# A change to a kernel

A Trainium2 kernel in raw Bass. Each change is traced through the code before it is run; then its result is given, and at the end why.

## The inputs

From the reference program:

~~~python
D_MODEL = 1024
BATCH = 1
SEQ = 512
DEPTH = 1
CHUNK = 64
Q_BLOCK = 128
N_MEM = 256
MIX_WIDTH = D_MODEL
FOX_WIDTH = MIX_WIDTH // 2
HGRN_WIDTH = MIX_WIDTH - FOX_WIDTH
FOX_HEAD_DIM = 64
FOX_HEADS = FOX_WIDTH // FOX_HEAD_DIM
HGRN_KEY_DIM = 128
HGRN_HEADS = HGRN_WIDTH // HGRN_KEY_DIM
HGRN_VAL_DIM = HGRN_WIDTH // HGRN_HEADS
X_HEADS = 4
X_HEAD_DIM = D_MODEL // X_HEADS
D_FF = 4 * D_MODEL
EPS = 1e-6
SPLITS = (FOX_WIDTH, FOX_WIDTH, FOX_WIDTH, FOX_HEADS, HGRN_WIDTH, HGRN_WIDTH, HGRN_WIDTH, HGRN_WIDTH)
IN_COLS = sum(SPLITS)
CONV_CH = D_MODEL
CONV_K = 31
D_INNER = 2 * D_MODEL
HEAD_DIM = 64
N_HEADS = D_INNER // HEAD_DIM
N_GROUPS = 8
HEADS_PER_GROUP = N_HEADS // N_GROUPS
D_STATE = 128
SSM_CONV_K = 4
XBC_CH = D_INNER + 2 * N_GROUPS * D_STATE
FFN_HIDDEN = ((8 * D_MODEL // 3 + 255) // 256) * 256
RMS_EPS = 1e-6
LN_EPS = 1e-5
OFF_Z = 2 * CONV_CH
OFF_XBC = OFF_Z + D_INNER
OFF_DT = OFF_XBC + XBC_CH
OFF_GATE = OFF_DT + N_HEADS
def setup_inputs(seed=0):
    out = dict(first_inputs(seed))
    for name, value in second_inputs(seed + 1).items():
        if name != "x":
            out[name + "_2"] = value
    return out
def setup_inputs(seed=0):
    import zlib
    import numpy as np
    out = dict(_drawn_inputs(seed))
    spreads = {}
    factors = {'hgrn_lb_logits': 7.492,
     'hgrn_norm_g': 4.696,
     'norm_x_g': 8.0,
     'norm_mem_g': 8.0,
     'gate_b_2': 8.0,
     'glu_b_2': 5.726,
     'conv_dw_b_2': 3.191,
     'conv_ln_b_2': 6.3,
     'conv_pw_b_2': 3.911,
     'ssm_conv_b_2': 2.914,
     'norm_ff_g': 8.0}
    for name, (base, spread) in spreads.items():
        noise = np.random.default_rng([zlib.crc32(name.encode()), seed]).standard_normal(out[name].shape)
        drawn = base * np.exp(spread * noise) if base else spread * noise
        out[name] = jnp.asarray(drawn.astype(out[name].dtype))
    for name, factor in factors.items():
        out[name] = (out[name] * factor).astype(out[name].dtype)
    return out
~~~

## The kernel

This version passes the check below. Parts that the changes do not touch are left out, as marked.

~~~python
from contextlib import ExitStack
import concourse.bass as bass
from concourse import mybir
import numpy as np
P = 128
S = 512
D = 1024
KT = D // P
TT = S // P
NMEM = 256
MT = NMEM // P
EPS = 1e-6
# ... lines 13 to 17 left out
FD = 64
# ... lines 19 to 21 left out
CONV_K = 31
SK = 4
GROUPS = 8
HPG = 4
NSH = GROUPS * HPG
FF2 = 2816
# ... lines 28 to 34 stand in the diff
I32 = mybir.dt.int32
ALU = mybir.AluOpType
ACT = mybir.ActivationFunctionType
AX_X = mybir.AxisListType.X
def stream():
    at, out = {}, []
    def add(name, items):
        at[name] = len(out)
# ... lines 43 to 55 left out
                 [("w1", KT * c + t) for t in range(KT)] + [("w2", t, c) for t in range(KT)]])
    add("dt", [("dt", 0)])
    add("glu", [x for t in range(KT) for x in (("val", t), ("glu", t))])
# ... lines 59 to 65 stand in the diff
    add("gconv", [("gconv", t) for t in range(KT)])
    add("pw", [("pw", t) for t in range(KT)])
    add("w_out2", [("w_out2", t) for t in range(KT)])
    f = 0
    for c, n in enumerate(CHUNK2):
        add(f"gu{c}", [x for t in range(n) for x in (("gate", f + t), ("up", f + t))])
# ... lines 72 to 76 left out
AT, STREAM = stream()
# ... lines 78 to 111 left out
ARENA = 15366
# ... lines 113 to 116 left out
def block_kernel(nc, xT, memT, weights, weights6, vectors, consts, scratch, spill, outT):
    with ExitStack() as ctx:
# ... lines 119 to 121 left out
        def sem(name):
            if name not in sems:
                sems[name] = ctx.enter_context(nc.semaphore(name))
            return sems[name]
# ... lines 126 to 137 left out
        std = sb("std", [P, S])
        sq = sb("sq", [P, 2, S])
        xt = sb("xt", [P, 2, S])
        small = sb("small", [P, 256])
        arena = sb("arena", [P, ARENA])
# ... lines 143 to 145 left out
        def carve(base, at, *shape):
            n = int(np.prod(shape))
            a = base[:, at[0]:at[0] + n]
            at[0] += n
            assert at[0] <= (ARENA if base is arena else 2 * KT * S), at[0]
            if len(shape) == 2:
                return a.rearrange("p (a b) -> p a b", a=shape[0])
            if len(shape) == 3:
                return a.rearrange("p (a b c) -> p a b c", a=shape[0], b=shape[1])
            return a
        bank = [ctx.enter_context(nc.psum_tensor(f"bank{s}", [P, S], F32)) for s in range(4)]
        work = [ctx.enter_context(nc.psum_tensor(f"work{s}", [P, S], F32)) for s in range(4)]
        def V(name, t=0, n=1):
            return vec[:, VOFF[name] + t:VOFF[name] + t + n]
        def C(name, t=0):
            return cst[:, COFF[name] + t * P:COFF[name] + (t + 1) * P]
        ones, ident, tri = C("ones"), C("ident"), C("tri")
# ... lines 163 to 169 left out
        at = [0]
# ... lines 171 to 176 left out
        at = [0]
# ... lines 178 to 180 left out
        at = [r1]
        fPT = carve(arena, at, 2, S)
        at = [r1 + HG * S]
        memk, memv = carve(arena, at, KT * NMEM), carve(arena, at, MT, D)
        at = [r4]
        fS = carve(arena, at, 4, S)
        at = [r1 + 2 * S]
        nfb = carve(arena, at, 2, S)
        at = [0]
        xqf, xP = carve(arena, at, KT * S), carve(arena, at, 4, NMEM)
        at = [r1]
        xPT = carve(arena, at, 2, MT, S)
        at = [0]
        VW = S + CONV_K - 1
        vpad = carve(arena, at, KT, VW)
        r5 = at[0]
        rawp = carve(arena, at, 2, S + SK - 1)
        xf = carve(arena, at, 4, S)
        xdt, xde, btok = carve(arena, at, TT, 2 * P), carve(arena, at, 3, 2 * P), carve(arena, at, 3, P)
        zs2 = carve(arena, at, 2, 2, S)
        cbm, Ab, Mm = carve(arena, at, S), carve(arena, at, 2, S), carve(arena, at, 2, S)
        Ss, acs = carve(arena, at, 3, P), carve(arena, at, S)
        staged = reset
        lev = cst[:, COFF["lev"]:COFF["lev"] + 2 * S]
# ... lines 205 to 211 stand in the diff
        def cv(t):
            return vpad[:, t, 0:S]
# ... lines 214 to 220 stand in the diff
        bank_free = [sem(f"bank_free{s}") for s in range(4)]
        wk_done = [sem(f"wk_done{s}") for s in range(4)]
        wk_free = [sem(f"wk_free{s}") for s in range(4)]
        x_ready, h_upd, sq_done, ssum_rdy = sem("x_ready"), sem("h_upd"), sem("sq_done"), sem("ssum_rdy")
# ... lines 225 to 237 left out
        uses, used = {}, [0] * 4
        def wait_full(eng, key):
            b, n = uses[key]
            eng.wait_ge(wk_done[b], n + 1)
            return work[b]
        def free(ins, key):
            ins.then_inc(wk_free[uses[key][0]], 1)
        def wait_read(eng, key):
            b, n = uses[key]
            eng.wait_ge(wk_free[b], n + 1)
        block = ctx.enter_context(nc.Block())
        @block.tensor
        def _(pe):
            mm, turn = nc.tensor.matmul, nc.tensor.transpose
            def strip(j, X, kts=range(KT), xn=None, i=None, per=4, w=S):
# ... lines 253 to 256 left out
                for n, k in enumerate(kts):
                    if xn is not None:
                        pe.wait_ge(x_ready, val(xn[n] + 1, i, KT))
# ... lines 260 to 262 left out
                    last = mm(bank[s][:, 0:w], lo, tile(X[0], k, w), start=False, stop=(n == len(kts) - 1))
                last.then_inc(strip_done, 1)
            def tiles_from(name, n=KT):
                return [XN[name] + k for k in range(n)]
            def work_bank(key, b):
                uses[key] = (b, used[b])
                if used[b]:
                    pe.wait_ge(wk_free[b], used[b])
                used[b] += 1
                return work[b]
            def norm(k, b=3):
                w = work_bank(("norm", k), b)
                pe.wait_ge(ssum_rdy, k + 1)
                mm(w[:, :], ones, ssum[:, :], start=True, stop=True).then_inc(wk_done[b], 1)
            def turn_tile(key, b, src, n=TT):
                w = work_bank(key, b)
                for c in range(n):
                    last = turn(w[:, c * P:(c + 1) * P], src[:, c * P:(c + 1) * P], ident)
                last.then_inc(wk_done[b], 1)
# ... lines 282 to 298 left out
            for t in range(HG):
                for l in range(LEVELS):
# ... lines 301 to 312 left out
                    for c in range(TT):
                        last = mm(w[:, c * P:(c + 1) * P], a[:, c * P:(c + 1) * P], b[:, c * P:(c + 1) * P],
                                  start=True, stop=True)
                    last.then_inc(wk_done[l % 2], 1)
# ... lines 317 to 321 left out
                for c in range(3):
                    last = mm(w[:, c * P:(c + 1) * P], hkt[:, c, :], hgi[:, c, t * P:(t + 1) * P],
                              start=True, stop=True)
                last.then_inc(wk_done[3], 1)
# ... lines 326 to 328 left out
                for c in range(TT):
                    last = mm(w[:, c * P:(c + 1) * P], hgi[:, c, t * P:(t + 1) * P], hattn[:, c * P:(c + 1) * P],
                              start=True, stop=(c == 0))
                    if c:
                        last = mm(w[:, c * P:(c + 1) * P], hS[:, c - 1, :], hZ[:, 2, c * P:(c + 1) * P],
                                  start=False, stop=True)
                last.then_inc(wk_done[2], 1)
                w = work_bank(("hn", t), 3)
                wait_read(pe, ("ho", t))
                mm(w[:, :], ones, sq[:, t % 2, :], start=True, stop=True).then_inc(wk_done[3], 1)
            def nf(hd):
# ... lines 340 to 342 left out
                mm(w[:, :], ident[0:FH, hd:hd + 1].broadcast_to([FH, P]), fneg[0:FH, :], start=True,
                   stop=True).then_inc(wk_done[2], 1)
            def fox_scores(u):
                hd, i = u // TT, u % TT
# ... lines 347 to 350 left out
                mm(w[:, i * P:(i + 1) * P], ident_bf[:, :], neg_bf[:, :], start=False, stop=True)\
                    .then_inc(wk_done[u % 2], 1)
            def fox_out(u):
                hd, i = u // TT, u % TT
# ... lines 355 to 358 left out
                for c in range(i + 1):
                    last = mm(work[3][po:po + FD, i * P:(i + 1) * P], fv[:, c, hd * FD:(hd + 1) * FD],
                              fPT[:, u % 2, c * P:(c + 1) * P], start=(c == 0), stop=(c == i))
                if u % 8 == 7:
                    last.then_inc(wk_done[3], 1)
# ... lines 364 to 395 left out
            def x_scores(u):
# ... lines 397 to 400 left out
                for c in range(2):
                    k = 2 * a + c
                    last = mm(w[:, 0:NMEM], xqf[:, k * S + i * P:k * S + (i + 1) * P],
                              memk[:, k * NMEM:(k + 1) * NMEM], start=(c == 0), stop=(c == 1))
                last.then_inc(wk_done[u % 2], 1)
            def x_out(k):
# ... lines 407 to 409 left out
                for c in range(MT):
                    last = mm(w[:, :], memv[:, c, k * P:(k + 1) * P], xPT[:, a % 2, c, :],
                              start=(c == 0), stop=(c == MT - 1))
                last.then_inc(wk_done[3], 1)
# ... lines 414 to 445 left out
            w = work_bank("dacs", 2)
            pe.wait_ge(sem("s_acs"), 1)
            for c in range(TT):
                turn(w[:, c * NSH:(c + 1) * NSH], xt[0:NSH, 1, c * P:(c + 1) * P], ident[0:NSH, 0:NSH])
# ... lines 450 to 455 stand in the diff
                    pe.wait_ge(sem("g_xf"), 4 * g + q + 1)
                    turn_tile(("x", g, q), q, x[q])
                pe.wait_ge(sem("g_xf"), 4 * g + 4)
                turn_tile(("b", g), 2, x[2], 3)
                w = work_bank(("cb", g), 3)
                for c in range(TT):
# ... lines 462 to 518 stand in the diff
                    norm(NORM["conv"])
                if n == 5:
# ... lines 521 to 528 left out
            for c, nt in enumerate(CHUNK2):
                if c == 0:
                    for n in range(2 * nt):
                        strip(AT["gu0"] + n, XA, xn=tiles_from("ffn") if n == 0 else None)
# ... lines 533 to 542 left out
        def _(sp):
# ... lines 544 to 565 left out
        def _(pool):
            def low(j):
# ... lines 568 to 616 stand in the diff
                pool.drain().then_inc(h_upd, 1)
            lows(AT["gu0"] + 4, NS)
        @block.scalar
        def _(act):
            act_ = nc.scalar.activation
            def high(j, i=None, per=4):
                act.wait_ge(raw_ready[j % 2], val(16 * (j // 2 + 1), i, 8 * per))
                act_(wh[j % 4][:, :], raw[j % 2][:, :], ACT.Copy)
                act_(wl[j % 4][:, :], raw[j % 2][:, :], ACT.Copy, scale=-1.0).then_inc(w_neg, 1)
            def step(j, i=None, per=4, last=False):
                if j + 4 < NS and not last:
                    act.wait_ge(strip_done, val(j + 1, i, per))
                    high(j + 4, i, per)
            def square(src, t, k, w=S):
                act.wait_ge(h_upd, k + 1)
                act_(sq[:, t % 2, 0:w], src, ACT.Square).then_inc(sq_done, 1)
            def high_tile(src, g, t, k, w=S):
                act.wait_ge(h_upd, k + 1)
                act_(tile(XA[0], t, w), src, ACT.Identity, scale=g).then_inc(hi_done, 1)
                act_(sq[:, t % 2, 0:w], src, ACT.Square).then_inc(sq_done, 1)
# ... lines 637 to 639 left out
            def eps_ap(e):
                return cst[:, COFF["eps"] + (0 if e == EPS else 1):COFF["eps"] + (0 if e == EPS else 1) + 1]
# ... lines 642 to 650 left out
            act_(neg_bf[:, :], C("neg"), ACT.Copy).then_inc(const_rdy, 1)
            root(NORM["in"])
            act.wait_ge(sem("lb_sub"), 1)
            act_(s_tmp[:, 4:12], s_tmp[:, 4:12], ACT.Exp).then_inc(sem("lb_exp"), 1)
# ... lines 655 to 657 left out
            for n in range(3 * HG):
                step(AT["hgrn"] + n)
                t = n % 4
                if n < 4:
                    act.wait_ge(sem("hg_raw"), n + 1)
                    act_(tile(hb, t), tile(hkk, t), ACT.Sigmoid)
                    act_(tile(hkk, t), tile(hkk, t), ACT.Sigmoid, scale=-1.0).then_inc(sem("hg_sig"), 1)
# ... lines 665 to 682 left out
            def level_exps(t, l):
# ... lines 684 to 687 left out
                act_(e[:, :, half:], e[:, :, half:], ACT.Exp).then_inc(sem("h_e"), 1)
            for t in range(HG):
                if t == 0:
                    level_exps(t, 1)
                for l in range(1, LEVELS):
# ... lines 693 to 702 left out
                    if t == 2 and l == 5:
                        act.wait_ge(sem("f_abs"), 1)
                        act_(xt[0:FH, 0, :], xt[0:FH, 0, :], ACT.Exp, scale=-1.0).then_inc(sem("f_exp"), 1)
# ... lines 706 to 709 left out
                act_(hE[:, 0, :], hE[:, 0, :], ACT.Exp).then_inc(sem("h_eb"), 1)
                act.wait_ge(sem("h_z"), 7 * t + LEVELS - 1)
                act_(hE[:, 1, :], tile(hb, t), ACT.Exp).then_inc(sem("h_eb"), 1)
# ... lines 713 to 725 left out
            def nf(hd):
                ps = wait_full(act, ("nf", hd))
# ... lines 728 to 789 left out
            for t in range(KT):
                act.wait_ge(sem("pre_x"), t + 1)
                act_(tile(XA[0], t), xt[:, t % 2, :], ACT.Copy).then_inc(hi_done, 1)
            step(AT["dt"])
            act.wait_ge(sem("s_abs"), 1)
            act_(xt[0:NSH, 0, :], xt[0:NSH, 0, :], ACT.Exp, scale=-1.0)
            act_(s_nea[0:NSH, :], V("a_log")[0:NSH, :], ACT.Exp).then_inc(sem("s_exp"), 1)
            act.wait_ge(sem("s_one"), 1)
            act_(xt[0:NSH, 1, :], xt[0:NSH, 1, :], ACT.Ln).then_inc(sem("s_exp"), 1)
            act.wait_ge(sem("s_acs"), 1)
            act.dma_start(scratch, acs[0:NSH, :]).then_inc(sem("acs_out"), 16)
            for n in range(2 * KT):
                j, t = AT["glu"] + n, n // 2
                step(j)
                if n % 2:
                    if t > 1:
                        act.wait_ge(sem("glu_v"), t - 1)
                    act.wait_ge(strip_done, j + 1)
# ... lines 808 to 817 stand in the diff
                ins.then_inc(bank_free[j % 4], 1)
            def group_in(g, k):
                j = AT["ssd", g, k]
# ... lines 821 to 823 left out
                if k < 4:
# ... lines 825 to 828 left out
                    leave(act_(r[:, SK - 1:], ps[:, :], ACT.Copy), j)
                    act.drain()
                    ct = [2 * g, 2 * g + 1, 16 + g, 24 + g][k]
                    act_(x, r[:, 0:S], ACT.Identity, bias=V("sc_b", ct), scale=V("sc_w", ct * SK))
                    act.drain().then_inc(sem("g_tap"), 1)
                else:
                    if g >= 2:
                        act.wait_ge(x_ready, x_of_group(g - 2) + 2)
                    leave(act_(zs2[:, g % 2, k - 4, :], ps[:, :], ACT.Silu), j)
                    act.drain().then_inc(sem("g_z"), 1)
                if 1 <= k <= 4:
                    act.wait_ge(sem("g_raw"), 4 * g + k)
                    if g >= 2:
                        act.wait_ge(sem("g_y"), 2 * g - 2)
                    act_(xfs[g % 2][k - 1], xt[:, (k - 1) % 2, :], ACT.Silu).then_inc(sem("g_xf"), 1)
# ... lines 844 to 859 stand in the diff
                if q:
# ... lines 861 to 867 stand in the diff
                act.wait_ge(strip_done, j + 1)
                if after:
                    act.wait_ge(*after)
                leave(act_(gates[t], bank[j % 4][:, :], ACT.Sigmoid, bias=V("gate_b", col + t)), j)
            act.wait_ge(sem("acs_out"), 16)
# ... lines 873 to 883 stand in the diff
                            if t:
                                act.wait_ge(sem("out0"), 16 * t)
                            leave(act_(staged, bank[j % 4][:, :], ACT.Copy), j)
                            act.drain().then_inc(sem("staged"), 1)
# ... lines 888 to 904 stand in the diff
                        y_square(g, 0)
                    elif k == 5 and g + 1 < GROUPS:
                        spread(2 * g + 2)
            y_square(GROUPS - 1, 1)
            act.wait_ge(sem("out0"), 16 * KT)
            act.dma_start(acc.rearrange("p (a b) -> p a b", a=KT), spill).then_inc(sem("acc_in"), 16)
            gate("gssm", KT, 6)
            group_root(GROUPS - 1)
            gate("gssm", KT, 7)
# ... lines 914 to 931 left out
            for t in range(KT):
                gate("gconv", 0, t, (sem("acc_g"), KT))
            act.drain().then_inc(sem("gates_s"), 1)
            for t in range(KT):
                step(AT["pw"] + t)
                act.wait_ge(sem("mixed"), t + 1)
                act_(tile(XA[0], t), tile(acc, t), ACT.Copy).then_inc(hi_done, 1)
            for n in range(KT):
# ... lines 940 to 942 left out
                if n == 0:
                    act.wait_ge(x_ready, XN["mix"] + KT)
# ... lines 945 to 953 left out
            for c, nt in enumerate(CHUNK2):
                turns = nt // 2
                with act.Fori(0, turns) as i:
                    for u in range(4):
                        step(AT[f"gu{c}"] + u, i)
                        if u % 2 == 0:
                            act.wait_ge(sem("ff_g"), i * 2 + (k + u // 2 + 1))
                            act_(sq[:, u // 2, :], xt[:, u // 2, :], ACT.Sigmoid).then_inc(sem("ff_s"), 1)
# ... lines 962 to 968 left out
        def _(dve):
            TTop, STT, TS = nc.vector.tensor_tensor, nc.vector.scalar_tensor_tensor, nc.vector.tensor_scalar
# ... lines 971 to 974 left out
            def leave(ins, j):
                ins.then_inc(bank_free[j % 4], 1)
            def split(src, X, k, w=S):
                copy(tile(X[0], k, w), src)
                dve.drain()
                TTop(tile(X[1], k, w), src, tile(X[0], k, w).bitcast(F32), ALU.subtract).then_inc(x_ready, 1)
# ... lines 981 to 987 left out
            def low_tile(src, g, t, name, w=S):
                dve.wait_ge(hi_done, HI[name] + t + 1)
                STT(tile(XA[1], t, w), src, g, tile(XA[0], t, w).bitcast(F32), ALU.mult, ALU.subtract)\
                    .then_inc(x_ready, 1)
# ... lines 992 to 1021 left out
            for n in range(3 * HG):
# ... lines 1023 to 1025 left out
                if 10 <= n <= 11:
                    dve.wait_ge(wk_done[t % 2], uses[("gi", t - 2)][1] + 1)
# ... lines 1028 to 1176 left out
            def fox_logits(u):
                hd, n = u // TT, (u % TT + 1) * P
                if u % TT == 0:
                    wait_read(dve, ("nf", hd))
                ps = wait_full(dve, ("fs", u))
                if u >= 4:
                    dve.wait_ge(wk_done[2], uses[("ft", u - 4)][1] + 1)
# ... lines 1184 to 1187 left out
            def mem_in_strip(n):
# ... lines 1189 to 1192 left out
                else:
                    t = n - KT
                    if t >= 2:
                        dve.wait_ge(wk_done[2], uses[("mv", t - 2)][1] + 1)
# ... lines 1197 to 1204 left out
            def split_work(key, k):
# ... lines 1206 to 1209 left out
                dve.drain().then_inc(x_ready, 1)
# ... lines 1211 to 1244 left out
            for u in range(XH * TT):
# ... lines 1246 to 1249 left out
                if u + 2 < XH * TT:
                    if u > 1:
                        dve.wait_ge(wk_done[2], uses[("xt", u - 2)][1] + 1)
# ... lines 1253 to 1294 left out
            def pre_low(t):
                dve.wait_ge(hi_done, HI["pre"] + t + 1)
                TTop(tile(XA[1], t), xt[:, t % 2, :], tile(XA[0], t).bitcast(F32), ALU.subtract).then_inc(x_ready, 1)
# ... lines 1298 to 1306 left out
            leave(TS(acs[0:NSH, :], ps[0:NSH, :], V("dt_b")[0:NSH, :], None, ALU.add), AT["dt"])
            dve.drain()
            STT(xt[0:NSH, 0, :], acs[0:NSH, :], -1.0, acs[0:NSH, :], ALU.mult, ALU.max)
            dve.drain().then_inc(sem("s_abs"), 1)
            one_plus(NSH, sem("s_exp"), sem("s_one"))
            log_one_plus(NSH, sem("s_exp"))
            STT(xt[0:NSH, 1, :], acs[0:NSH, :], 0.0, xt[0:NSH, 1, :], ALU.max, ALU.add)
            dve.drain()
            TS(acs[0:NSH, :], xt[0:NSH, 1, :], s_nea[0:NSH, :], -1.0, ALU.mult, ALU.mult)
            dve.drain()
# ... lines 1317 to 1335 stand in the diff
                ps = taken(j)
                v = vpad[:, t, CONV_K - 1:]
                leave(STT(v, ps[:, :], V("glu_b", t), sq[:, t % 2, :], ALU.add, ALU.mult), j)
# ... lines 1339 to 1344 stand in the diff
                dve.wait_ge(sem("g_tap"), 4 * g + k + 1)
                for tap in range(1, SK):
                    STT(x, rawp[:, k % 2, tap:tap + S], V("sc_w", ct * SK + tap), x, ALU.mult, ALU.add)
# ... lines 1348 to 1350 left out
            def heads(a):
                return a.rearrange("p c (h v) -> p c h v", h=2)
# ... lines 1353 to 1359 stand in the diff
                              dt.broadcast_to([P, TT, 2, 64]), ALU.mult), ("x", g, q))
                ps = wait_full(dve, ("cb", g))
# ... lines 1362 to 1388 stand in the diff
                free(STT(y, xfs[g % 2][q], V("dskip", 2 * g + q), ps[:, :], ALU.mult, ALU.add), ("y", g, q))
                dve.wait_ge(sem("g_z"), 2 * g + q + 1)
                dve.drain()
# ... lines 1392 to 1404 stand in the diff
                for q in range(2):
                    copy(tile(XB[0], 2 * (g % 4) + q), zs2[:, g % 2, q, :])
                dve.drain()
                for q in range(2):
                    k = 2 * (g % 4) + q
                    TTop(tile(XB[1], k), zs2[:, g % 2, q, :], tile(XB[0], k).bitcast(F32), ALU.subtract)\
                        .then_inc(x_ready, 1)
            ssm_y = std
            for g in range(-1, GROUPS):
                for k in range(6):
                    if g >= 0:
                        if k == 0:
# ... lines 1417 to 1438 stand in the diff
                dve.drain()
                TTop(ssum[:, :], ssum[:, :], cv(n), ALU.add)
# ... lines 1441 to 1471 left out
            for n in range(KT):
                dve.wait_ge(hi_done, HI["conv"] + n + 1)
                TTop(tile(XB[1], n), cv(n), tile(XB[0], n).bitcast(F32), ALU.subtract).then_inc(x_ready, 1)
            dve.wait_ge(sem("gates_s"), 2)
            def mix_low(n):
                dve.wait_ge(hi_done, HI["mix"] + n + 1)
                TTop(tile(XA[1], n), tile(acc, n), tile(XA[0], n).bitcast(F32), ALU.subtract).then_inc(x_ready, 1)
# ... lines 1479 to 1542 left out
def strip_of(w, n, k0=0, kn=KT):
    part = w[k0 * P:(k0 + kn) * P, n * P:(n + 1) * P]
    if part.shape[1] < P:
        part = np.pad(part, ((0, 0), (0, P - part.shape[1])))
# ... lines 1547 to 1551 left out
def lay_out(x):
# ... lines 1553 to 1556 left out
    part = {n: w_in[:, o[i]:o[i + 1]] for i, n in enumerate(["fq", "fk", "fv", "ff", "gq", "gf", "gi", "gg"])}
# ... lines 1558 to 1567 left out
    cols = {"mix_g": g["norm_mix_g"], "mem_g": g["norm_mem_g"], "x_g": g["norm_x_g"], "ff_g": g["norm_ff_g"],
# ... lines 1569 to 1574 left out
    cols = {k: columns(v) for k, v in cols.items()}
# ... lines 1576 to 1593 left out
~~~

## The check

Each version is built for the chip and then run in the instruction-level simulator with its race detector on. The run must end, and the outputs must be finite and agree with the reference within bounds. A version can fail by a data race, a semaphore race, a deadlock, NaN or inf, wrong values, a read of memory that it has not written, or a refusal by the build. The simulator fills memory that was never written with NaN and refuses most reads of bytes that still belong to an earlier tile.

## Change 1, to the kernel above

~~~diff
--- before.py
+++ after.py
@@ -28,7 +28,7 @@
 F2T = FF2 // P
 CHUNK2 = [8, 8, 6]
 STRIP = KT * P
-OUT0_AT = {2: [0], 3: [1, 2], 4: [3, 4], 5: [5, 6, 7]}
+OUT0_AT = {(5, 4): [0], (5, 5): [1, 2], (6, 0): [3, 4], (6, 1): [5], (6, 2): [6, 7]}
 F32 = mybir.dt.float32
 F32R = mybir.dt.float32r
 BF16 = mybir.dt.bfloat16
@@ -59,7 +59,7 @@
     for g in range(GROUPS):
         for k, item in enumerate(group_strips(g)):
             add(("ssd", g, k), [item])
-            for t in OUT0_AT.get(k, []) if g == 5 else []:
+            for t in OUT0_AT.get((g, k), []):
                 add(("out0", t), [("ssmout", t, 0)])
     add("gssm", [("gssm", t) for t in range(KT)])
     add("ssmout1", [("ssmout", t, 1) for t in range(KT)])
@@ -205,7 +205,7 @@
         xfs = [[lev[:, 0:S], lev[:, S:2 * S], acs, rstd[:, :]], [xf[:, n, :] for n in range(4)]]
         gates = [lev[:, 0:S], lev[:, S:2 * S], acs, rstd[:, :], zs2[:, 0, 0, :], zs2[:, 0, 1, :],
                  xt[:, 0, :], xt[:, 1, :]]
-        dacs = carve(arena, at, 2, TT, NSH)
+        dts, nacs = carve(arena, at, TT, NSH), carve(arena, at, TT, NSH)
         at = [r5]
         acc = carve(arena, at, KT * S)
         mu, rs2 = carve(arena, at, S), carve(arena, at, S)
@@ -214,7 +214,9 @@
         s_lb, s_oml, s_nea = small[:, 0:4], small[:, 4:8], small[:, 8:9]
         s_nm, s_rs, s_ri, s_eb = small[:, 16:20], small[:, 20:24], small[:, 28:32], small[:, 24:28]
         s_tmp = small[:, 32:64]
-        s_dte, s_dl = small[:, 64:72], small[:, 72:80]
+        s_gr = small[:, 64:68]
+        dte = small[:, 68:68 + 3 * NSH].rearrange("p (c h) -> p c h", c=3)
+        dl = small[:, 68 + 3 * NSH:68 + 5 * NSH].rearrange("p (c h) -> p c h", c=2)
         raw_ready = [sem(f"raw_ready{s}") for s in range(NRAW)]
         w_neg, strip_done = sem("w_neg"), sem("strip_done")
         w_lo = [sem(f"w_lo{s}") for s in range(4)]
@@ -450,6 +452,11 @@
                 last = turn(w[:, (TT + c) * NSH:(TT + c + 1) * NSH], acs[0:NSH, c * P:(c + 1) * P],
                             ident[0:NSH, 0:NSH])
             last.then_inc(wk_done[2], 1)
+            def last_rows():
+                w = work_bank("aend", 3)
+                wait_read(pe, "dacs")
+                mm(w[:, 0:3 * NSH], ident[:, P - 1:P].broadcast_to([P, P]), nacs[:, 0:3, :].rearrange("p c h -> p (c h)"),
+                   start=True, stop=True).then_inc(wk_done[3], 1)
             def group_turns(g):
                 x = xfs[g % 2]
                 for q in range(2):
@@ -462,57 +469,72 @@
                     last = mm(w[:, c * P:(c + 1) * P], x[2][:, c * P:(c + 1) * P], x[3][:, c * P:(c + 1) * P],
                               start=True, stop=True)
                 last.then_inc(wk_done[3], 1)
-            def pair_states(g, q):
-                w = work_bank(("st", g, q), 0)
+            def group_states(g):
                 wait_read(pe, ("b", g))
-                pe.wait_ge(sem("g_xde"), 2 * g + q + 1)
-                for c in range(3):
-                    last = mm(w[:, c * P:(c + 1) * P], btok[:, c, :], xde[:, c, q * P:(q + 1) * P],
-                              start=True, stop=True)
-                last.then_inc(wk_done[0], 1)
+                pe.wait_ge(sem("g_xde"), g + 1)
+                for q in range(2):
+                    w = work_bank(("st", g, q), q)
+                    for c in range(3):
+                        last = mm(w[:, c * P:(c + 1) * P], btok[:, c, :], xde[:, c, q * P:(q + 1) * P],
+                                  start=True, stop=True)
+                    last.then_inc(wk_done[q], 1)
             def pair_out(g, q):
-                w = work_bank(("y", g, q), 1)
+                w = work_bank(("y", g, q), q)
+                pe.wait_ge(sem("g_st"), 2 * g + q + 1)
                 pe.wait_ge(sem("g_cp"), 2 * g + q + 1)
-                pe.wait_ge(sem("g_ab"), 2 * g + q + 1)
-                for hh in range(2):
-                    o = w[hh * 64:(hh + 1) * 64, :]
-                    for c in range(TT):
-                        last = mm(o[:, c * P:(c + 1) * P], xdt[:, c, q * P + hh * 64:q * P + (hh + 1) * 64],
+                for c in range(TT):
+                    for hh in range(2):
+                        last = mm(w[hh * 64:(hh + 1) * 64, c * P:(c + 1) * P],
+                                  xdt[:, c, q * P + hh * 64:q * P + (hh + 1) * 64],
                                   Mm[:, hh, c * P:(c + 1) * P], start=True, stop=(c == 0))
-                        if c:
-                            last = mm(o[:, c * P:(c + 1) * P], Ss[:, c - 1, hh * 64:(hh + 1) * 64],
-                                      Ab[:, hh, c * P:(c + 1) * P], start=False, stop=True)
-                last.then_inc(wk_done[1], 1)
-            def group_norm(g):
+                    for hh in range(2 if c else 0):
+                        last = mm(w[hh * 64:(hh + 1) * 64, c * P:(c + 1) * P],
+                                  Ss[:, c - 1, hh * 64:(hh + 1) * 64],
+                                  Ab[:, hh, c * P:(c + 1) * P], start=False, stop=True)
+                last.then_inc(wk_done[q], 1)
+            def group_sums(g):
                 w = work_bank(("gn", g), 3)
                 pe.wait_ge(sem("g_sq"), g + 1)
-                mm(w[:, :], ones, sq[:, 0, :], start=True, stop=False)
-                mm(w[:, :], ones, sq[:, 1, :], start=False, stop=True).then_inc(wk_done[3], 1)
+                for c in range(TT):
+                    for q in range(2):
+                        last = mm(w[:, c:c + 1], sq[:, q, c * P:(c + 1) * P], ones[:, 0:1],
+                                  start=(q == 0), stop=(q == 1))
+                last.then_inc(wk_done[3], 1)
+            def group_spread(g):
+                w = work_bank(("gr", g), 3)
+                pe.wait_ge(sem("g_rr"), g + 1)
+                for c in range(TT):
+                    last = mm(w[:, c * P:(c + 1) * P], s_gr[:, c:c + 1].broadcast_to([P, P]), ident,
+                              start=True, stop=True)
+                last.then_inc(wk_done[3], 1)
             for g in range(-1, GROUPS):
                 for k in range(6):
                     if g + 1 < GROUPS:
                         strip(AT["ssd", g + 1, k], XA)
-                        for t in OUT0_AT.get(k, []) if g == 4 else []:
+                        for t in OUT0_AT.get((g + 1, k), []):
                             strip(AT["out0", t], XB, xn=tiles_from("y0") if t == 0 else None)
                     else:
                         strip(AT["gssm"] + k, XA)
                     if g < 0:
+                        if k == 0:
+                            last_rows()
                         continue
                     if k == 0:
                         group_turns(g)
                     elif k == 1:
-                        pair_states(g, 0)
+                        group_states(g)
                         if g:
-                            group_norm(g - 1)
+                            group_sums(g - 1)
                     elif k == 2:
                         pair_out(g, 0)
-                    elif k == 3:
-                        pair_states(g, 1)
+                    elif k == 3 and g:
+                        group_spread(g - 1)
                     elif k == 5:
                         pair_out(g, 1)
             strip(AT["gssm"] + 6, XA)
-            group_norm(GROUPS - 1)
+            group_sums(GROUPS - 1)
             strip(AT["gssm"] + 7, XA)
+            group_spread(GROUPS - 1)
             for n in range(KT):
                 strip(AT["ssmout1"] + n, XB, xn=tiles_from("y1") if n == 0 else None)
                 if n == 2:
@@ -568,49 +590,14 @@
                 w = weights[j] if j < NS_FULL else weights6[j - NS_FULL]
                 pool.wait_ge(w_neg, j + 1)
                 pool.dma_start(wl[j % 4][:, 0:w.shape[1]], w, accum_op=ALU.add).then_inc(w_lo[j % 4], 16)
-            first = (AT["ssd", 0, 0] + 4) // 4 * 4
-            for j in range(first):
-                low(j)
             if LAST_BLOCK == 1:
+                for j in range(AT["dt"]):
+                    low(j)
                 return
-            def decays(g, q):
-                n, hd = 2 * g + q, 4 * g + 2 * q
-                a4 = Ab.rearrange("p h (c l) -> p h c l", c=TT)
-                acol = dacs[:, 1, :, hd:hd + 2].rearrange("p c (h o) -> p h c o", o=1)
-                pool.wait_ge(sem("spread"), 16 * (n + 1))
-                if n == 0:
-                    wait_read(pool, "dacs")
-                sub = nc.gpsimd.tensor_tensor
-                sub(s_dte.rearrange("p (h c o) -> p h c o", h=2, o=1), a4[:, :, :, P - 1:P], acol, ALU.subtract)
-                pool.drain().then_inc(sem("g_dte"), 1)
-                sub(Mm.rearrange("p h (c l) -> p h c l", c=TT), a4, acol.broadcast_to([P, 2, TT, P]), ALU.subtract)
-                pool.drain()
-                nc.gpsimd.tensor_scalar(Mm[:, :, :], Mm[:, :, :], 0.0, None, ALU.min)
-                pool.drain().then_inc(sem("g_seg"), 1)
-            def decayed_c(g, q):
-                pool.wait_ge(sem("g_exp"), 3 * (2 * g + q) + 3)
-                pool.wait_ge(sem("g_xf"), 4 * g + 4)
-                c = xfs[g % 2][3].rearrange("p (a b) -> p a b", a=1)
-                nc.gpsimd.tensor_tensor(Ab[:, :, :], Ab[:, :, :], c.broadcast_to([P, 2, S]), ALU.mult)
-                pool.drain().then_inc(sem("g_ab"), 1)
-            j = first
-            for g in range(-1, GROUPS):
-                for k in range(6):
-                    at_slot = AT["ssd", g + 1, k] if g + 1 < GROUPS else AT["gssm"] + k
-                    at_slot += len(OUT0_AT.get(k, [])) if g == 4 else 0
-                    if k in (1, 4) and g >= 0:
-                        decayed_c(g, k // 3)
-                    while j <= at_slot + 4:
-                        low(j)
-                        j += 1
-                    if k == 5 and g + 1 < GROUPS:
-                        decays(g + 1, 0)
-                    if k == 2 and g >= 0:
-                        decays(g, 1)
             def lows(j, end):
                 for n in range(j, end):
                     low(n)
-            lows(j, AT["gu0"] + 4)
+            lows(0, AT["gu0"] + 4)
             for n in range(KT):
                 pool.wait_ge(sem("post_x"), n + 1)
                 nc.gpsimd.tensor_tensor(tile(h, n), tile(h, n), xt[:, n % 2, :], ALU.add)
@@ -808,10 +795,11 @@
                     act_(sq[:, t % 2, :], bank[j % 4][:, :], ACT.Sigmoid, bias=V("glu_b", KT + t))
                     act.drain().then_inc(bank_free[j % 4], 1)
             ps = wait_full(act, "dacs")
-            free(act_(dacs.rearrange("p a b c -> p (a b c)"), ps[:, 0:2 * TT * NSH], ACT.Copy), "dacs")
+            act_(dts.rearrange("p b c -> p (b c)"), ps[:, 0:TT * NSH], ACT.Copy)
+            free(act_(nacs.rearrange("p b c -> p (b c)"), ps[:, TT * NSH:2 * TT * NSH], ACT.Copy, scale=-1.0), "dacs")
             def spread(n):
                 if n:
-                    act.wait_ge(wk_done[1], uses[("y", (n - 1) // 2, (n - 1) % 2)][1] + 1)
+                    act.wait_ge(wk_done[(n - 1) % 2], uses[("y", (n - 1) // 2, (n - 1) % 2)][1] + 1)
                 act.dma_start(Ab[:, :, :], scratch[2 * n:2 * n + 2, :].partition_broadcast(P))\
                     .then_inc(sem("spread"), 16)
             def leave(ins, j):
@@ -844,16 +832,20 @@
             def x_of_group(g):
                 return XN["y0" if g < 4 else "y1"] + 2 * (g % 4)
             def exps(g, q):
-                n = 2 * g + q
-                act.wait_ge(sem("g_dte"), n + 1)
-                act_(s_dte, s_dte, ACT.Exp).then_inc(sem("g_exp"), 1)
-                act.wait_ge(sem("g_seg"), n + 1)
-                act_(Mm[:, :, :], Mm[:, :, :], ACT.Exp).then_inc(sem("g_exp"), 1)
-                a4 = Ab.rearrange("p h (c l) -> p h c l", c=TT)
-                act_(s_dl.rearrange("p (h c o) -> p h c o", h=2, o=1), a4[:, :, :, P - 1:P], ACT.Exp)
+                n, hd = 2 * g + q, 4 * g + 2 * q
+                act.wait_ge(sem("spread"), 16 * (n + 1))
+                for hh in range(2):
+                    for c in range(TT):
+                        ins = act_(Mm[:, hh, c * P:(c + 1) * P], Ab[:, hh, c * P:(c + 1) * P], ACT.Exp,
+                                   bias=nacs[:, c, hd + hh:hd + hh + 1])
+                ins.then_inc(sem("g_exp"), 1)
                 act.drain()
-                act_(Ab[:, :, :], Ab[:, :, :], ACT.Exp)
-                act.drain().then_inc(sem("g_exp"), 1)
+                act_(Ab[:, :, :], Ab[:, :, :], ACT.Exp).then_inc(sem("g_exp"), 1)
+            def chunk_ends():
+                ps = wait_full(act, "aend")
+                act_(dl.rearrange("p c h -> p (c h)"), ps[:, NSH:3 * NSH], ACT.Exp, scale=-1.0)
+                act.wait_ge(sem("s_dte"), 1)
+                free(act_(dte.rearrange("p c h -> p (c h)"), dte.rearrange("p c h -> p (c h)"), ACT.Exp), "aend")
             def y_square(g, q):
                 act.wait_ge(sem("g_y"), 2 * g + q + 1)
                 ins = act_(sq[:, q, :], zs2[:, g % 2, q, :], ACT.Square)
@@ -861,7 +853,7 @@
                     ins.then_inc(sem("g_sq"), 1)
             def group_root(g):
                 ps = wait_full(act, ("gn", g))
-                free(act_(std[:, :], ps[:, :], ACT.Sqrt, bias=eps_ap(EPS), scale=1.0 / (2 * P)), ("gn", g))
+                free(act_(s_gr, ps[:, 0:TT], ACT.Sqrt, bias=eps_ap(EPS), scale=1.0 / (2 * P)), ("gn", g))
             def gate(name, col, t, after=None):
                 j = AT[name] + t
                 step(j)
@@ -873,11 +865,16 @@
             spread(0)
             for g in range(-1, GROUPS):
                 for k in range(6):
-                    if k == 3 and g >= 0:
-                        exps(g, 1)
+                    if g >= 0:
+                        if k == 1:
+                            exps(g, 0)
+                        elif k == 2 and g:
+                            group_root(g - 1)
+                        elif k == 4:
+                            exps(g, 1)
                     if g + 1 < GROUPS:
                         group_in(g + 1, k)
-                        for t in OUT0_AT.get(k, []) if g == 4 else []:
+                        for t in OUT0_AT.get((g + 1, k), []):
                             j = AT["out0", t]
                             step(j)
                             act.wait_ge(strip_done, j + 1)
@@ -888,17 +885,16 @@
                             act.wait_ge(sem("staged"), t + 1)
                             act.dma_start(spill[:, t, :], staged).then_inc(sem("out0"), 16)
                     else:
-                        gate("gssm", KT, k, (sem("g_y"), 13 + k) if k < 2 else (x_ready, x_of_group(6) + 2))
+                        gate("gssm", KT, k, (sem("g_y"), 13 + min(k, 1)) if k < 4 else (x_ready, x_of_group(6) + 2))
                     if g < 0:
+                        if k == 1:
+                            chunk_ends()
                         continue
                     if k == 0:
                         if g:
                             y_square(g - 1, 1)
-                        exps(g, 0)
                         ps = wait_full(act, ("b", g))
                         free(act_(btok[:, :, :], blocks(ps[:, 0:3 * P]), ACT.Copy), ("b", g))
-                    elif k == 1 and g:
-                        group_root(g - 1)
                     elif k == 2:
                         spread(2 * g + 1)
                     elif k == 4:
@@ -1317,19 +1313,21 @@
             nc.vector.tensor_tensor_scan(acs[0:NSH, :], reset[0:NSH, :], acs[0:NSH, :], 0.0, ALU.mult, ALU.add)
             dve.drain().then_inc(sem("s_acs"), 1)
             def depthwise(part):
-                t, first = part // 4, CONV_K - 1 - part % 4 * 8
+                t, first = part // 8, CONV_K - 1 - part % 8 * 4
                 v, c = vpad[:, t, :], ssum[:, :]
-                if part % 4 == 0:
+                if part % 8 == 0:
                     TS(c, v[:, CONV_K - 1:], V("dw_w", t * CONV_K + CONV_K - 1), V("dw_b", t), ALU.mult, ALU.add)
-                for k in range(min(first, CONV_K - 2), max(first - 8, -1), -1):
+                for k in range(min(first, CONV_K - 2), max(first - 4, -1), -1):
                     dve.drain()
                     STT(v[:, 0:S] if k == 0 else c, v[:, k:k + S], V("dw_w", t * CONV_K + k), c, ALU.mult, ALU.add)
                 dve.drain()
-            parts = iter(range(4 * KT))
-            glu_parts = [0, 2, 1, 2, 1, 2, 1, 1]
-            dw_slots = {(g, k): 1 for g in range(GROUPS) for k in (3, 5)}
-            dw_slots |= {(4, 2): 1, (4, 3): 2, (4, 4): 1, (4, 5): 4}
-            assert sum(glu_parts) + sum(dw_slots.values()) == 4 * KT
+            parts = iter(range(8 * KT))
+            glu_parts = [2, 3, 3, 3, 4, 3, 3, 3]
+            dw_slots = {(-1, k): 1 for k in range(6)}
+            dw_slots |= {(g, k): n for g in range(GROUPS) for k, n in ((3, 1), (5, 2))}
+            for at_slot, n in (((4, 4), 1), ((4, 5), 2), ((5, 0), 2), ((5, 1), 1), ((5, 2), 2), ((7, 0), 1), ((7, 1), 1)):
+                dw_slots[at_slot] = dw_slots.get(at_slot, 0) + n
+            assert sum(glu_parts) + sum(dw_slots.values()) == 8 * KT
             for t in range(KT):
                 j = AT["glu"] + 2 * t
                 dve.wait_ge(bank_free[(j + 1) % 4], (j + 1) // 4 + 1)
@@ -1339,6 +1337,11 @@
                 dve.drain().then_inc(sem("glu_v"), 1)
                 for _ in range(glu_parts[t]):
                     depthwise(next(parts))
+            def chunk_ends():
+                ps = wait_full(dve, "aend")
+                TTop(dte.rearrange("p c h -> p (c h)"), nacs[:, 0:3, :].rearrange("p c h -> p (c h)"),
+                     ps[:, 0:3 * NSH], ALU.subtract)
+                dve.drain().then_inc(sem("s_dte"), 1)
             def convolve(g, k):
                 ct = [2 * g, 2 * g + 1, 16 + g, 24 + g][k]
                 x = xt[:, k % 2, :]
@@ -1353,7 +1356,7 @@
             def group_tokens(g):
                 for q in range(2):
                     ps = wait_full(dve, ("x", g, q))
-                    dt = dacs[:, 0, :, 4 * g + 2 * q:4 * g + 2 * q + 2].rearrange("p c (h o) -> p c h o", o=1)
+                    dt = dts[:, :, 4 * g + 2 * q:4 * g + 2 * q + 2].rearrange("p c (h o) -> p c h o", o=1)
                     if g == 0:
                         wait_read(dve, "dacs")
                     free(TTop(heads(xdt[:, :, q * P:(q + 1) * P]), ps[:, :].rearrange("p (c h v) -> p c h v", c=TT, h=2),
@@ -1362,27 +1365,33 @@
                 free(TTop(blocks(cbm), blocks(ps[:, :]),
                           tri.rearrange("p (a b) -> p a b", a=1).broadcast_to([P, TT, P]), ALU.mult), ("cb", g))
                 dve.drain()
-            def to_end(g, q):
-                dve.wait_ge(sem("g_exp"), 3 * (2 * g + q) + 1)
-                TTop(heads(xde[:, :, q * P:(q + 1) * P]), heads(xdt[:, 0:3, q * P:(q + 1) * P]),
-                     s_dte.rearrange("p (h c o) -> p c h o", h=2, o=1)[:, 0:3].broadcast_to([P, 3, 2, 64]), ALU.mult)
+            def to_end(g):
+                if g == 0:
+                    wait_read(dve, "aend")
+                TTop(xde.rearrange("p c (h v) -> p c h v", h=HPG), xdt[:, 0:3, :].rearrange("p c (h v) -> p c h v", h=HPG),
+                     dte[:, :, HPG * g:HPG * (g + 1)].rearrange("p c (h o) -> p c h o", o=1).broadcast_to([P, 3, HPG, 64]),
+                     ALU.mult)
                 dve.drain().then_inc(sem("g_xde"), 1)
             def products(g, q):
                 n = 2 * g + q
-                dve.wait_ge(sem("g_exp"), 3 * n + 2)
-                TTop(Mm[:, :, :], Mm[:, :, :], cbm.rearrange("p (a b) -> p a b", a=1).broadcast_to([P, 2, S]), ALU.mult)
+                dve.wait_ge(sem("g_exp"), 2 * n + 1)
+                STT(Mm[:, :, :], Mm[:, :, :], 1.0, cbm.rearrange("p (a b) -> p a b", a=1).broadcast_to([P, 2, S]),
+                    ALU.min, ALU.mult)
+                dve.wait_ge(sem("g_exp"), 2 * n + 2)
+                c = xfs[g % 2][3].rearrange("p (a b) -> p a b", a=1)
+                TTop(Ab[:, :, :], Ab[:, :, :], c.broadcast_to([P, 2, S]), ALU.mult)
+                dve.drain().then_inc(sem("g_cp"), 1)
+            def states(g, q):
                 ps = wait_full(dve, ("st", g, q))
-                dve.wait_ge(sem("g_exp"), 3 * n + 3)
                 copy(Ss[:, 0, :], ps[:, 0:P])
                 for c in (1, 2):
                     dve.drain()
-                    dl = s_dl.rearrange("p (h c) -> p h c", h=2)[:, :, c:c + 1].broadcast_to([P, 2, 64])
-                    TTop(Ss[:, c, :].rearrange("p (h v) -> p h v", h=2),
-                         Ss[:, c - 1, :].rearrange("p (h v) -> p h v", h=2), dl, ALU.mult)
-                    dve.drain()
-                    ins = TTop(Ss[:, c, :], Ss[:, c, :], ps[:, c * P:(c + 1) * P], ALU.add)
+                    for hh in range(2):
+                        hd = 4 * g + 2 * q + hh
+                        ins = STT(Ss[:, c, hh * 64:(hh + 1) * 64], Ss[:, c - 1, hh * 64:(hh + 1) * 64],
+                                  dl[:, c - 1, hd:hd + 1], ps[:, c * P + hh * 64:c * P + (hh + 1) * 64], ALU.mult, ALU.add)
                 free(ins, ("st", g, q))
-                dve.drain().then_inc(sem("g_cp"), 1)
+                dve.drain().then_inc(sem("g_st"), 1)
             def pair_out(g, q):
                 ps = wait_full(dve, ("y", g, q))
                 y = ssm_y[:, :]
@@ -1392,13 +1401,16 @@
                 z = zs2[:, g % 2, q, :]
                 TTop(z, y, z, ALU.mult)
                 dve.drain().then_inc(sem("g_y"), 1)
+            def group_recip(g):
+                wait_read(dve, ("gn", g))
+                nc.vector.reciprocal(s_gr, s_gr)
+                dve.drain().then_inc(sem("g_rr"), 1)
             def group_out(g):
-                wait_read(dve, ("gn", g))
-                nc.vector.reciprocal(std[:, :], std[:, :])
-                dve.drain()
+                ps = wait_full(dve, ("gr", g))
                 for q in range(2):
                     z = zs2[:, g % 2, q, :]
-                    STT(z, z, V("ssm_g", 2 * g + q), std[:, :], ALU.mult, ALU.mult)
+                    ins = STT(z, z, V("ssm_g", 2 * g + q), ps[:, :], ALU.mult, ALU.mult)
+                free(ins, ("gr", g))
                 dve.drain()
                 if g == 4:
                     dve.wait_ge(strip_done, AT["out0", KT - 1] + 1)
@@ -1417,22 +1429,27 @@
                             if g:
                                 pair_out(g - 1, 1)
                             group_tokens(g)
-                            to_end(g, 0)
+                            to_end(g)
                         elif k == 1:
                             products(g, 0)
+                            states(g, 0)
                         elif k == 2:
                             if g:
-                                group_out(g - 1)
-                            to_end(g, 1)
-                        elif k == 3:
+                                group_recip(g - 1)
                             pair_out(g, 0)
-                        elif k == 4:
-                            products(g, 1)
-                        for _ in range(dw_slots.get((g, k), 0)):
-                            depthwise(next(parts))
+                            states(g, 1)
+                        elif k == 3 and g:
+                            group_out(g - 1)
                     if g + 1 < GROUPS and (k < 3 or k == 4):
                         convolve(g + 1, min(k, 3))
+                    if k == 4 and g >= 0:
+                        products(g, 1)
+                    if (g, k) == (-1, 0):
+                        chunk_ends()
+                    for _ in range(dw_slots.get((g, k), 0)):
+                        depthwise(next(parts))
             pair_out(GROUPS - 1, 1)
+            group_recip(GROUPS - 1)
             group_out(GROUPS - 1)
             copy(ssum[:, :], cv(0))
             for n in range(1, KT):
~~~

### Trace

1. The hunks, in order.
   - OUT0_AT: keyed by (g,k), moving the out0 strips to (5,4)..(6,2).
   - `dacs` becomes `dts`, `nacs`.
   - `small` gains s_gr 64:68, dte 68:164, dl 164:228.
   - PE: last_rows on work3, group_states on work0/1, y on work q, group_sums and group_spread on work3.
   - Pool: loses all its arithmetic.
   - ACT: exps uses bias `nacs`; adds chunk_ends; group_root writes s_gr; gate waits change.
   - DVE: depthwise in 64 parts; adds chunk_ends, states, group_recip; products takes over the C multiply.

2. Space. The old dacs was 2·4·32 = 256 floats; dts plus nacs is 128+128 = 256, so the arena is unchanged. `small` ends at 68+160 = 228 of 256. The printed s_tmp ends at 64. Any unseen use of columns 68 and up is not guessed at.

3. Stream. out0 has 1+2+2+1+2 = 8 strips as before. PE and ACT look up `(g + 1, k)`, matching `("ssd", g, k)` in the stream. The first out0 strip, at loop (4,4), needs x_ready of group 3; group_out(3) runs on DVE at (4,3). The last runs at loop (5,2). group_out(4) at (5,3) waits `strip_done, AT["out0", KT-1] + 1`, which PE has already issued without needing it. No cycle.

4. last_rows. lhsT[k,m] = ident[k,127], so out[m,n] = nacs[127,n] = −acs_end. PE waits for "dacs", which ACT frees on the nacs copy, after dts in the same FIFO. The broadcast stationary form already exists in nf. dte = nacs − ps = acs_end − acs_s ≤ 0; dl = exp(−ps[32:96]) covers chunks 1 and 2, and states reads `dl[:, c - 1, ...]` for c = 1, 2. Correct.

5. chunk_ends order. DVE writes dte, drains, increments s_dte; ACT then takes the exponential and frees "aend"; DVE to_end(0) waits for that. work3 goes to cb(0) only after the free, when both readers are finished. Do ACT's dl read and DVE's subtract meet in work3? Both wait only for "aend", and the Trainium skill's PSUM page counts read against read in one bank as a collision. On ACT, group_in(0,1) first waits g_raw ≥ 1, which convolve(0,0) should provide (its last lines are omitted), then runs a 512-column Silu, then reads. DVE issues its 96-column read right after that convolve, and "aend" is full long before. The reads are unordered by semaphore, but by that sequence DVE's short read ends during the Silu. The bytes are only read by both. This stays a risk, not an established overlap.

6. exps and spread. For n=0: spread ≥ 16; eight activations give exp(Ab + nacs) into Mm; g_exp becomes 1; drain; Ab is exponentiated in place; g_exp becomes 2. products waits for 2n+1 then 2n+2, giving 1,2 for n=0 and 31,32 for n=15. The WAR on Mm and Ab against PE's y(n−1) is closed by `wk_done[(n - 1) % 2]` in spread; y now lives in bank q, so the parity matches.

7. Does removing the min before Exp matter? Where l < s, acs_l − acs_s is positive and may pass 88, giving inf in Mm. `STT(..., 1.0, cbm, ALU.min, ALU.mult)` clamps inf to 1, then multiplies by a masked 0, so outputs stay finite and the kept half is unaltered. The values of a_log and dt_b are not printed, so an overflow is possible but not shown; an intermediate inf would be harmless to the stated output test.

8. C multiply on DVE. `xfs[g % 2][3]` is written before g_xf 4g+4; PE waited for that before cb, and DVE waited for cb in group_tokens. Its overwrite at g+2 waits g_y ≥ 2(g+2)−2 = 2g+2, after products(g,1). Closed.

9. States and y. xde: to_end(g) overwrites after DVE has waited for both st(g−1) banks. Ss: states(g,1) follows DVE pair_out(g,0), which waited for y(g,0); states(g+1,0) follows pair_out(g,1). PE y waits for g_st and g_cp at 2g+q+1. In pair_out both hh starts touch different quadrants, and each column's accumulation finishes before the next column's `start=True` clears bits, so nothing is lost. Head 4g+2q+hh matches column q·128+hh·64.

10. Bank orders. work0/1 run x, st, y, each freed by DVE. work3 runs aend, cb, gn, gr, cb. gn(g−1) at k=1 needs cb freed at DVE k=0. gr at k=3 needs gn freed by ACT at the start of k=2 and g_rr from DVE k=2. cb(g+1) needs gr freed at DVE k=3. For g=4 as a middle trip: y(4,1) at PE k=5 needs products(4,1) at DVE k=4 and exps(4,1) at ACT k=4, whose spread(9) was issued at k=2 after y(4,0). No loop.

11. Norm. group_sums gives out[token, c] = sum over both q, each pair closed before the next start. s_gr is rooted, then inverted after `wait_read(dve, ("gn", g))`. group_spread: lhsT[k,m] = s_gr[k,c] against ident yields s_gr[n,c] in column n. group_root(g) overwrites s_gr only after gn(g), issued by PE behind gr(g−1). The STT in group_out has one PSUM tensor. Legal.

12. Gates. gates 0..3 alias xfs[0] of group 6. k=0 waits g_y 13, k=1..3 wait 14; y(6,1) lies after products(6,1), the last reader of rstd. k=4,5 reuse zs2[:,0] after x_ready of group 6, produced at DVE (7,3). Closed. acc_in overwrites rawp, xf and xdt after y_square(7,1) waited g_y 16, and PE y(7,1) precedes that.

13. Depthwise. Part 0 does tap 30 plus 29..27; parts 1..6 do 26..3; part 7 does 2..0: 31 taps. Glu parts 24, slots 6+24+10 = 40, total 64. Cumulative glu parts stay below 8(t+1), so no tile is read early. The slot call sits outside both branches and covers (−1,k) and (7,k).

14. Pool. The removed waits (spread, dacs, g_exp, g_xf) belonged only to removed arithmetic. lows still waits `w_neg, j + 1` before each accumulating DMA, and the range 0..AT["gu0"]+4 is contiguous.

15. Weighing. No certain fault emerges. The riskiest items are the exponential before the min, closed for outputs by `ALU.min, ALU.mult`, and the shared work3 read in chunk_ends, kept apart in time but not by a semaphore. The new moved read of C is closed by the cb wait. The forecast is a pass, with an intermediate inf as the leading alternative.

Verdict before the run: it passes the check (chance of passing: 68 in 100).

### Result

The version failed with a data race.

~~~text
PsumBankConflict: PSUM bank conflict (core 0): DVE READ(work3) and the earlier Activation READ(work3) both use PSUM bank 7, partitions 0-31, and nothing orders them: the earlier instruction is Activation instruction #652 and engine DVE is only synchronized with Activation instructions through #646.
Prior Instruction I-10526 : ACT Activation wait:S[wk_done3]>=27 out=[dt.float32@small_set+164:[[256, 128], [1, 64]]] in=[dt.float32@work3_set+32:[[512, 128], [1, 64]], 0, -1, 0] func=ActivationFunctionType.Exp 
Current Instruction I-13894 : DVE TensorTensor wait:S[wk_done3]>=27 out=[dt.float32@small_set+68:[[256, 128], [1, 96]]] in=[dt.float32@arena_set+15222:[[15366, 128], [1, 96]], dt.float32@work3_set:[[512, 128], [1, 96]]] op=AluOpType.subtract 
~~~

## Trying a fix

Step 5 found it: both `chunk_ends` readers of `work3` wait only for `wk_done3` ≥ 27, so Activation #652 (`dl`, I-10526) and the DVE subtract (I-13894) are unordered in bank 7. ACT's existing `s_dte` wait must come before its `dl` read; that orders both without another semaphore.

~~~diff
--- before.py
+++ after.py
@@ -844,6 +844,6 @@
             def chunk_ends():
                 ps = wait_full(act, "aend")
+                act.wait_ge(sem("s_dte"), 1)
                 act_(dl.rearrange("p c h -> p (c h)"), ps[:, NSH:3 * NSH], ACT.Exp, scale=-1.0)
-                act.wait_ge(sem("s_dte"), 1)
                 free(act_(dte.rearrange("p c h -> p (c h)"), dte.rearrange("p c h -> p (c h)"), ACT.Exp), "aend")
             def y_square(g, q):
~~~

DVE drains its subtract before raising `s_dte`, so ACT reads `work3` only afterwards, and the `aend` release then covers both readers. DVE needs nothing from ACT between the bank's fill and that increment, so no cycle appears. No count or space changes. The remaining risk is a second fault in the reordered pipeline that the early stop hid, such as a reuse of `small` or an omitted wait; the later printed hand-offs hold. Chance of passing: 76 in 100.

The patched version produced NaN or inf.

~~~text
NonfiniteError: dt.float32@arena_set+12278:[[15366, 128], [1, 128]]_acted has 49 nonfinite elements, 0.299072265625%
~~~

### A second try, on top of the first

The first fault is gone and a hidden one shows. By the printed carves, `Ab` starts at 12150, so `arena_set+12278` is `Ab[:, 0, 128:256]`, the input of an Exp in `exps` at c = 1. The 49 elements are 0.299 % of 128·128. That Exp takes acs_l − acs_s; where l < s the difference is positive and overflows. Step 7 saw this but called it harmless because `products` clamps later; the check examines the activation itself. The change dropped Pool's `ALU.min` with 0 before Exp. The repair must clamp the exponent first. ACT can do so alone: Identity with the `nacs` bias, Relu of the negative, Exp of the negative, giving exp(min(d, 0)). Pool stays free and no semaphore is added.

~~~diff
--- before.py
+++ after.py
@@ -837,8 +837,10 @@
                 for hh in range(2):
                     for c in range(TT):
-                        ins = act_(Mm[:, hh, c * P:(c + 1) * P], Ab[:, hh, c * P:(c + 1) * P], ACT.Exp,
-                                   bias=nacs[:, c, hd + hh:hd + hh + 1])
-                ins.then_inc(sem("g_exp"), 1)
+                        act_(Mm[:, hh, c * P:(c + 1) * P], Ab[:, hh, c * P:(c + 1) * P], ACT.Identity,
+                             bias=nacs[:, c, hd + hh:hd + hh + 1])
                 act.drain()
+                act_(Mm[:, :, :], Mm[:, :, :], ACT.Relu, scale=-1.0)
+                act.drain()
+                act_(Mm[:, :, :], Mm[:, :, :], ACT.Exp, scale=-1.0).then_inc(sem("g_exp"), 1)
                 act_(Ab[:, :, :], Ab[:, :, :], ACT.Exp).then_inc(sem("g_exp"), 1)
             def chunk_ends():
~~~

Relu(−d) is max(−d, 0), and its negative is min(d, 0), so Exp stays at or below about 1, while entries on the kept side of the diagonal keep their value. The drains separate the in-place passes and finish the reads of `Ab` before it is overwritten. `g_exp` still rises twice per pair, and `chunk_ends` takes only nonpositive exponents. Relu is new to the printed code, and the later groups and the moved norm have probably not run yet; a fault there is the main risk. Chance of passing: 77 in 100.

The patched version passed the check.

The pass confirms the patches together; the second run got past the bank conflict. They cure both faults under this check; no chip was run. The second patch meets the check's rule on intermediates: in the unpatched code `products` would have turned an inf in the masked half into 1 and then into 0, so by the printed lines the outputs did not depend on it. They give up the overlap of the two `work3` reads and the fused one-step Exp. The first forecast's "DVE needs nothing from ACT between the bank's fill and that increment" is false: `convolve(0, 0)` waits for `g_tap`, which may come after the fill. ACT raises it before its own `s_dte` wait, so no cycle follows.

## Why change 1 failed

The Trainium skill's PSUM page counts two engines on one bank and quadrant as a collision, reads against reads included, and the check wants a semaphore order between them. On a chip, reads that overlap in time raise an error and mostly return wrong data. Whether these two would overlap is not run; in the failing version nothing in the code forbids it. Before the change there was no "aend" bank, and ACT alone read "dacs" in PSUM.

The second run adds a rule: this check refuses a nonfinite value at the activation that makes it, even where a later instruction would clamp and mask it. A bound must therefore act on the exponent, before Exp. Pool's `nc.gpsimd.tensor_scalar(Mm[:, :, :], Mm[:, :, :], 0.0, None, ALU.min)` did that, and `g_seg` put it ahead of ACT's Exp.

The trace in hindsight. Step 5 went wrong. It found the exact pair and the rule, then wrote "DVE's short read ends during the Silu" and "This stays a risk, not an established overlap". It assumed that relative speed separates the reads. The check asks for an order, and the step itself said they are "unordered by semaphore". DVE's `chunk_ends` comes after `convolve(g + 1, min(k, 3))` at (-1, 0), and in the printed lines ACT waits for no event that follows the subtract before it reads `work3` to make `dl`.

Step 15 repeated the error: "kept apart in time but not by a semaphore" is a fault under this check, and "No certain fault emerges" does not follow.

Step 7 saw the second fault and judged it wrongly. It left the overflow as possible and called an intermediate inf "harmless to the stated output test". The second run stopped at that Exp, and the patched version, which bounds the exponent first, passed. Step 15's "closed for outputs by `ALU.min, ALU.mult`" looks only at what comes after the Exp.

Step 1's "Pool: loses all its arithmetic" is too wide: `decays` and `decayed_c` go, but the `nc.gpsimd.tensor_tensor(tile(h, n), tile(h, n), xt[:, n % 2, :], ALU.add)` after `lows` stays. That slip does not bear on either fault.

To carry over. When a change lets two engines access one PSUM bank in the same quadrant, reads included, find the semaphore order that puts one access after the other's completion. An estimate that one read is short does not order them. When a change moves a clamp from before an Exp to after it, bound the exponent again first: the check may stop at the overflow itself.
